# A change to a kernel

A Trainium2 kernel in raw Bass. Each change is traced through the code before it is run; then its result is given, and at the end why.

## The inputs

From the reference program:

~~~python
D_MODEL = 1024
BATCH = 1
SEQ = 256
DEPTH = 2
N_MIXERS = 2
N_MOBA = (DEPTH + 1) // 2
N_GDN = DEPTH // 2
MOBA_HEAD_DIM = 128
MOBA_HEADS = D_MODEL // MOBA_HEAD_DIM
MOBA_WIDTH = MOBA_HEADS * MOBA_HEAD_DIM
MOBA_BLOCK = 256
MOBA_TOP_K = 3
MOBA_Q_CHUNK = 64
MOBA_IN = 4 * MOBA_WIDTH
GDN_HEAD_DIM = 128
GDN_HEADS = D_MODEL // GDN_HEAD_DIM
GDN_WIDTH = GDN_HEADS * GDN_HEAD_DIM
GDN_CONV = 4
GDN_CHUNK = 64
GDN_IN = 4 * GDN_WIDTH + 2 * GDN_HEADS
DEEPNORM_ALPHA = (2.0 * DEPTH) ** 0.25
DEEPNORM_BETA = (8.0 * DEPTH) ** -0.25
LN_EPS = 1e-5
RMS_EPS = 1e-6
L2_EPS = 1e-6
ADA_INIT_SCALE = 0.1
NEG = -1e30
DEPTH_2 = 1
F32 = jnp.float32
EPS = 1e-6
MEM_LEN = 256
GRID_W = 64
CONV_W = 3
ML_HEADS = 4
ML_HEAD_DIM = 128
ML_WIDTH = ML_HEADS * ML_HEAD_DIM
ML_CHUNK = 64
NA_HEADS = 8
NA_HEAD_DIM = 64
NA_WIDTH = NA_HEADS * NA_HEAD_DIM
NA_WIN_ROWS_MAX = 8
NA_WIN_COLS = 16
XA_HEADS = 4
XA_HEAD_DIM = 128
XA_WIDTH = XA_HEADS * XA_HEAD_DIM
N_BRANCHES = 3
D_FF = 2816
def setup_inputs(seed=0):
    out = dict(first_inputs(seed))
    for name, value in second_inputs(seed + 1).items():
        if name != "x":
            out[name + "_2"] = value
    return out
def setup_inputs(seed=0):
    import zlib
    import numpy as np
    out = dict(_drawn_inputs(seed))
    spreads = {}
    factors = {'ln_g': 3.083,
     'gdn_norm_w': 25.836,
     'b_ml_igate_2': 64.0,
     'b_ml_conv_2': 21.582,
     'ml_norm_g_2': 19.131,
     'na_rpb_2': 28.637,
     'mem_norm_g_2': 8.0,
     'b_merge_gate_2': 8.0,
     'b_ffn_conv_2': 20.674,
     'ln_b': 4.091,
     'ffn_norm_g_2': 5.72}
    for name, (base, spread) in spreads.items():
        noise = np.random.default_rng([zlib.crc32(name.encode()), seed]).standard_normal(out[name].shape)
        drawn = base * np.exp(spread * noise) if base else spread * noise
        out[name] = __import__('jax').numpy.asarray(drawn.astype(out[name].dtype))
    for name, factor in factors.items():
        out[name] = (out[name] * factor).astype(out[name].dtype)
    return out
~~~

## The kernel

This version passes the check below. Parts that the changes do not touch are left out, as marked.

~~~python
from contextlib import ExitStack
import numpy as np
import concourse.bass as bass
from concourse import mybir
F32 = mybir.dt.float32
F32R = mybir.dt.float32r
ALU = mybir.AluOpType
ACT = mybir.ActivationFunctionType
X = mybir.AxisListType.X
P = 128
D = 1024
KT = D // P
S = 256
# ... lines 14 to 16 left out
LN_EPS = 1e-5
EPS = 1e-6
FF = 2816
# ... lines 20 to 28 stand in the diff
_n = 0
for _name, _count in STAGES:
# ... lines 31 to 36 stand in the diff
          ("merge_b", 24), ("ffn_norm", 8), ("ffn_conv", 66), ("ffn_conv_b", 22), ("final_norm", 8),
          ("a_log", 1), ("dt_bias", 1), ("b_ig", 1), ("b_fg", 1)]
PCOL = {}
# ... lines 40 to 45 left out
CCOL = {}
# ... lines 47 to 56 left out
def _program(nc, io, ctx):
    def sb(name, shape, dt=F32):
        return ctx.enter_context(nc.sbuf_tensor(name, shape, dt))
# ... lines 60 to 73 left out
    for kinds, order in turns.items():
        for kind in kinds:
            at = 0
# ... lines 77 to 80 left out
    def sem(name):
        name = shared.get(name, name)
        if name not in sems:
            sems[name] = ctx.enter_context(nc.semaphore(name))
# ... lines 85 to 91 stand in the diff
    in_lo = sb("in_lo", [P, FT, S], F32R)
    x_t = sb("x_t", [P, KT, S])
    proj = sb("proj", [P, 32, S])
    params = sb("params", [P, NPARAM])
    consts = sb("consts", [P, NCONST])
# ... lines 97 to 105 stand in the diff
    gcol = sb("gcol", [P, 2, 2, 8])
    gexp = sb("gexp", [P, 3, 8])
    mcol = sb("mcol", [P, 2, 2, ML_ROWS])
    small = sb("small", [P, 2, 16])
    work = sb("work", [P, 5 * 1024])
    memkv = sb("memkv", [P, 8, S])
    mem_vnat = sb("mem_vnat", [P, 2, 4 * P])
    ps = ctx.enter_context(nc.psum_tensor("ps", [P, 8, 512], F32))
# ... lines 114 to 119 stand in the diff
    lg = [area(2048, 2, S), area(2560, 2, S)]
    pt = area(3072, 2, S)
    gated = [area(3584, S), area(3840, S)]
    bias = [area(4096, 2, S), area(4608, 2, S)]
    cin = [area((S + 3) * u, S + 3) for u in range(GROUP)]
    fbuf = [area(2048 + 512 * u, 2, S) for u in range(2)]
# ... lines 126 to 136 left out
    ones = consts[:, CCOL["fw"]:CCOL["fw"] + P]
    def param(name, k=0, n=1, rows_=P):
        return params[0:rows_, PCOL[name] + k:PCOL[name] + k + n]
# ... lines 140 to 142 left out
    def half(bank, k):
        return ps[:, bank, k * S:(k + 1) * S]
# ... lines 145 to 151 stand in the diff
    @block.sync
    def _(sp):
        sp.dma_start(params[:], io["params"]).then_inc(sem("params_in"), 16)
        sp.dma_start(consts[:], io["consts"]).then_inc(sem("consts_in"), 16)
# ... lines 156 to 173 stand in the diff
    @block.tensor
    def _(pe):
        def project(name, a_hi, a_lo, first_in=0, width=S):
# ... lines 177 to 183 stand in the diff
                        for k in range(UNIT):
                            mm = pe.matmul(out, w[:, u, k * P:(k + 1) * P], a[:, first_in + k, :],
                                           start=(n == 0 and k == 0), stop=(n == 2 and k == UNIT - 1))
                    mm.then_inc(unit_done, 1)
        def split_mm(out, u, blocks, start, stop):
# ... lines 189 to 194 left out
        def sum_tiles(out, src, ready, name, tiles=KT):
# ... lines 196 to 199 left out
        def transposes(src, tiles, banks, name, per_bank=2):
            for t in range(tiles):
                bank = banks[(t // 2) % len(banks)]
                if t % 2 == 0 and t // 2 >= len(banks):
                    pe.wait_ge(*after(f"{name}_natural", t // 2 - len(banks) + 1))
                for c in range(2):
                    mm = pe.transpose(ps[:, bank, (t % 2) * S + c * P:(t % 2) * S + (c + 1) * P],
                                      src[:, t, c * P:(c + 1) * P], ident)
                if t % 2 == 1:
                    mm.then_inc(sem(f"{name}_turned"), 1)
        def attention(name, heads, q, k, v):
# ... lines 211 to 218 left out
            for h in range(heads):
# ... lines 220 to 232 left out
                for kt in range(2):
                    vh = v(h, kt)
                    m = vh.shape[-1]
# ... lines 236 to 251 stand in the diff
            if centred:
                sum_tiles(half(4, 0), x_t, f"{tag}_res", f"{tag}_sum")
# ... lines 254 to 268 left out
        for t in range(16):
# ... lines 270 to 272 left out
            pe.matmul(half(t % 4, 0), ones, gsq[:, t % 4, :], start=True, stop=True).then_inc(sem("gdn_sum"), 1)
# ... lines 274 to 394 left out
        for h in range(4):
            pe.wait_ge(*after("ml_hsq", h + 1))
            pe.matmul(half(h, 0), ones, gsq[:, h, :], start=True, stop=True).then_inc(sem("ml_hsum"), 1)
# ... lines 398 to 407 left out
        project("merge", in_hi, in_lo)
        pe.wait_ge(*after("in6m_lo", 4))
        pe.wait_ge(*after("na_out", 8))
        pe.wait_ge(*after("xa_out", 4))
        first = FIRST["branch"]
# ... lines 413 to 419 stand in the diff
                mm.then_inc(unit_done, 1)
        pe.wait_ge(*after("in7_lo", KT))
        project("w_out", in_hi, in_lo)
        norm_sums("ffn", False)
        pe.wait_ge(*after("in8_lo", KT))
        project("ffn_up", in_hi, in_lo)
        pe.wait_ge(*after("in9_lo", FT))
# ... lines 427 to 433 stand in the diff
                split_mm(ps[:, u // 3, 0:S], u % GROUP, blocks, u % 3 == 0, u % 3 == 2).then_inc(unit_done, 1)
        norm_sums("final", False)
    @block.scalar
    def _(act):
        act_in = [0]
        def link(ins):
# ... lines 440 to 462 stand in the diff
            return evac
        def split(tag, tiles, src, ready, ready_at, base=0):
            for k in range(tiles):
                act.wait_ge(*after(ready, ready_at(k)))
                act.copy(in_hi[:, base + k, :], src(k)).then_inc(sem(f"{tag}_hi"), 1)
        def squares(tag, src, ready=None):
            for k in range(KT):
                if ready:
                    act.wait_ge(*after(ready, k + 1))
                act.activation(sq[:, k, :], src[:, k, :], ACT.Square).then_inc(sem(f"{tag}_sq"), 1)
# ... lines 473 to 483 left out
        def gdn_out_root(act, h):
# ... lines 485 to 487 left out
            act.activation(rb[:, h % 4, :], half(h % 4, 0), ACT.Sqrt, bias=eps_col(EPS), scale=1.0 / P
                           ).then_inc(sem("gdn_rms"), 1)
        act.sem_inc(taken, GROUP)
# ... lines 491 to 503 stand in the diff
            for g in range(tiles // 2):
                act.wait_ge(*after(f"{name}_turned", g + 1))
                act.copy(dst[:, :, 2 * g * P:2 * (g + 1) * P].rearrange("p c (t d) -> p t c d", t=2),
                         ps[:, banks[g % len(banks)], :].rearrange("p (t c d) -> p t c d", t=2, c=2)
                         ).then_inc(sem(f"{name}_natural"), 1)
        def attention(name, heads, finish):
            for h in range(heads + 1):
# ... lines 511 to 519 left out
                if h < heads:
                    act.wait_ge(*after(f"{name}_turned_p", h + 1))
                    if h >= 1:
                        act.wait_ge(*after(f"{name}_pv", h))
                    act.copy(flat(pt), ps[:, 6, :]).then_inc(sem(f"{name}_pt"), 1)
        act.wait_ge(taken, all_taken("moba_in"))
        act.activation(proj[:, 24:32, :], proj[:, 24:32, :], ACT.Silu).then_inc(sem("moba_z"), 1)
        natural("moba_v", 8, (4, 5, 6, 7), vnat)
        def moba_finish(h):
# ... lines 529 to 535 stand in the diff
            root(tag, LN_EPS)
            for k in range(KT):
                act.wait_ge(*after(f"{tag}_scaled", k + 1))
                act.activation(x_t[:, k, :], sq[:, k, :], ACT.Identity, bias=param("ln_b", 8 * layer + k)
                               ).then_inc(sem(f"{tag}_x"), 1)
            if out_h:
                for k in range(KT):
                    act.wait_ge(*after(f"{tag}_x", k + 1))
                    act.activation(h_t[:, k, :], x_t[:, k, :], ACT.Identity, bias=mod[:, 1, k:k + 1],
                                   scale=mod[:, 1, 8 + k:9 + k]).then_inc(sem("h1"), 1)
        layer_norm("ln0", 0, True)
        split("in2", KT, lambda k: h_t[:, k, :], "h1", lambda k: k + 1)
        act.activation(gexp[0:8, 2, 0:1], param("a_log", 0, 1, 8), ACT.Exp).then_inc(sem("gdn_a"), 1)
# ... lines 549 to 554 left out
        def evac_conv(i, u):
            act.wait_ge(*after("conv_free", i * GROUP + (u + 1)))
            act.copy(cin[u][:, 3:3 + S], ps[:, u, 0:S])
            act.activation(proj[:, bass.ds(i * GROUP + u, 1), :], ps[:, u:u + 1, 0:S], ACT.Copy,
                           scale=params[:, bass.ds(i * GROUP + (PCOL["gdn_conv"] + 72 + u), 1)]).then_inc(taken, 1)
        project("gdn_in", evac_conv, groups=6)
        project("gdn_in", plain(proj), first_group=6, groups=2)
        act.wait_ge(taken, all_taken("gdn_in"))
# ... lines 563 to 567 left out
        act.copy(gcol[:].rearrange("p a b c -> p (a b c)"), ps[:, 6, 0:32]).then_inc(sem("gdn_col_done"), 1)
# ... lines 569 to 579 left out
        for g in range(4):
# ... lines 581 to 591 left out
            for m in range(2):
                h = 2 * g + m
                for c in range(2):
                    j = 2 * m + c
                    act.activation(kdg[:, j, :], ps[:, 2, j * P:(j + 1) * P], ACT.Copy,
                                   scale=gexp[:, c, h:h + 1]).then_inc(sem("gdn_kdg"), 1)
# ... lines 598 to 638 left out
        act.wait_ge(taken, all_taken("w_in"))
# ... lines 640 to 649 left out
        for h in range(4):
# ... lines 651 to 655 left out
            act.copy(flat(pt), ps[:, 6, :]).then_inc(sem("ml_pt"), 1)
            act.wait_ge(*after("ml_pv", h + 1))
            act.copy(proj[:, h, :], half(7, 0)).then_inc(sem("ml_h"), 1)
# ... lines 659 to 665 left out
        def high_of(name, base, h, rows_):
# ... lines 667 to 669 left out
            act.copy(in_hi[p0:p0 + rows_, base + t, :], ps[p0:p0 + rows_, 7, 0:S]).then_inc(sem(f"{name}_high"), 1)
# ... lines 671 to 673 left out
        def evac_gate(i, u):
            act.activation(proj[:, bass.ds(i * GROUP + u, 1), :], ps[:, u:u + 1, 0:S], ACT.Sigmoid,
                           bias=params[:, bass.ds(i * GROUP + (PCOL["merge_b"] + u), 1)]).then_inc(taken, 1)
        act.wait_ge(*after("in6m_lo", 4))
# ... lines 678 to 684 stand in the diff
        root("ffn", EPS)
        split("in8", KT, lambda k: h_t[:, k, :], "ffn_h", lambda k: k + 1)
        first = FIRST["ffn_up"]
        with act.Fori(0, COUNT["ffn_up"] // GROUP) as i:
            for m in range(2):
                act.wait_ge(unit_done, i * GROUP + (first + 2 * m + 1))
                act.wait_ge(*after("ffn_pair_free", i * 2 + (m + 1)))
                act.copy(cin[m][:, 1:1 + S], ps[:, 2 * m, 0:S]).then_inc(taken, 1)
# ... lines 693 to 702 stand in the diff
        split("in9", FT, lambda k: proj[:, k, :], "ffn_pair_free", lambda k: 2 + k + 1)
        first = FIRST["ffn_down"]
        for n in range(COUNT["ffn_down"]):
            if n % 3 == 2:
# ... lines 707 to 713 stand in the diff
    def _(dve):
        count = [0]
        def link(ins):
# ... lines 717 to 741 stand in the diff
                dve.tensor_tensor(in_lo[:, base + k, :], src(k), in_hi[:, base + k, :].bitcast(F32), ALU.subtract
                                  ).then_inc(sem(f"{tag}_lo"), 1)
        def h_tile(k):
            return h_t[:, k, :]
        for m in range(GROUP):
            link(dve.memset(cin[m], 0.0))
        link(dve.memset(small[:, 1, 14:15], EPS))
# ... lines 749 to 774 stand in the diff
                    dve.wait_ge(*after(f"{name}_scores", h + 1))
                    if h >= 2:
# ... lines 777 to 784 left out
                    for qt in range(2):
                        ins = dve.tensor_scalar(lg[h % 2][:, qt, :], lg[h % 2][:, qt, :], a[:, qt:qt + 1], None, ALU.mult)
                    ins.then_inc(sem(f"{name}_probs"), 1)
                if h >= 1:
                    finish(h - 1)
        def low_of(name, base, h, rows_):
# ... lines 791 to 793 left out
            dve.tensor_tensor(in_lo[p0:p0 + rows_, base + t, :], ps[p0:p0 + rows_, 7, 0:S],
                              in_hi[p0:p0 + rows_, base + t, :].bitcast(F32), ALU.subtract).then_inc(sem(f"{name}_out"), 1)
        def moba_logits(h):
            for qt in range(2):
                ins = dve.scalar_tensor_tensor(lg[h % 2][:, qt, :], half(4 + h % 2, qt), float(P) ** -0.5,
                                               strip("neg", qt), ALU.mult, ALU.add)
            ins.then_inc(sem("moba_logits"), 1)
        def moba_finish(h):
# ... lines 802 to 804 left out
            dve.tensor_tensor(gated[h % 2], half(7, 0), proj[:, 24 + h, :], ALU.mult).then_inc(sem("moba_out"), 1)
            dve.wait_ge(*after("in1_hi", h + 1))
            dve.tensor_tensor(in_lo[:, h, :], gated[h % 2], in_hi[:, h, :].bitcast(F32), ALU.subtract
# ... lines 808 to 815 stand in the diff
            for k in range(KT):
                dve.scalar_tensor_tensor(x_t[:, k, :], proj[:, k, :], mod[:, layer, 16 + k:17 + k], x_t[:, k, :],
                                         ALU.mult, ALU.add).then_inc(sem(f"{tag}_res"), 1)
            dve.wait_ge(*after(f"{tag}_sum", 1))
            link(dve.tensor_scalar(stat[:, 0, :], half(4, 0), 1.0 / D, None, ALU.mult))
# ... lines 821 to 825 left out
            for k in range(KT):
                dve.scalar_tensor_tensor(sq[:, k, :], x_t[:, k, :], param("ln_g", 8 * layer + k), stat[:, 1, :],
                                         ALU.mult, ALU.mult).then_inc(sem(f"{tag}_scaled"), 1)
        def rms(tag, src, dst, gain, done):
            dve.wait_ge(*after(f"{tag}_root", 1))
            link(dve.reciprocal(stat[:, 1, :], stat[:, 1, :]))
            for k in range(KT):
                dve.scalar_tensor_tensor(dst[:, k, :], src[:, k, :], param(gain, k), stat[:, 1, :],
                                         ALU.mult, ALU.mult).then_inc(sem(done), 1)
# ... lines 835 to 837 left out
        dve.tensor_scalar(x_t[:], x_t[:], ALPHA, None, ALU.mult).then_inc(sem("x_alpha"), 1)
        for m in range(GROUP):
            dve.memset(cin[m][:, 0:3], 0.0).then_inc(sem("edges"), 1)
# ... lines 841 to 847 left out
        for c in range(2):
            ins = dve.tensor_tensor_scan(rows[0:8, 2, c * P:(c + 1) * P], rows[0:8, 4, c * P:(c + 1) * P],
                                         rows[0:8, 0, c * P:(c + 1) * P], 0.0, ALU.add, ALU.add)
        ins.then_inc(sem("gdn_rows"), 1)
        def conv(i, u):
            first = FIRST["gdn_in"]
            dve.wait_ge(taken, i * GROUP + (GROUP + first + u + 1))
            tile = proj[:, bass.ds(i * GROUP + u, 1), :]
            for n, tap in enumerate((2, 1, 0)):
                if n:
                    dve.wait_ge(*after("conv_tap", i * 8 + (2 * u + n)))
                ins = dve.scalar_tensor_tensor(tile, cin[u][:, tap:tap + S].rearrange("p (a b) -> p a b", a=1),
                                               params[:, bass.ds(i * GROUP + (PCOL["gdn_conv"] + 24 * tap + u), 1)],
                                               tile, ALU.mult, ALU.add)
                ins.then_inc(sem("conv_tap") if n < 2 else sem("conv_free"), 1)
# ... lines 863 to 865 left out
        for t in range(16):
            dve.wait_ge(*after("gdn_len", t + 1))
            link(dve.reciprocal(rb[:, t % 4, :], rb[:, t % 4, :]))
            dve.scalar_tensor_tensor(proj[:, t, :], proj[:, t, :], float(P) ** -0.5 if t < 8 else 1.0, rb[:, t % 4, :],
                                     ALU.mult, ALU.mult).then_inc(sem("gdn_unit"), 1)
# ... lines 871 to 873 left out
        for g in range(4):
            dve.wait_ge(*after("gdn_bc", g + 1))
            dve.wait_ge(*after("gdn_qe", 2 * (g + 1)))
            for m in range(2):
# ... lines 878 to 881 left out
                for c in range(2):
                    ins = dve.tensor_scalar(dec[:, 2 * m + c, :], ps[:, m, c * P:(c + 1) * P], gcol[:, 0, c, h:h + 1],
# ... lines 884 to 941 left out
        for t in range(8):
            if t >= 4:
                dve.wait_ge(*after("ml_qk", t - 3))
            out, src = gsq[:, t % 4, :], proj[:, t, :]
# ... lines 946 to 954 left out
        for h in range(4):
            dve.wait_ge(*after("ml_scores", h + 1))
            for d in range(2):
                for qt in range(2):
                    r = h + 32 * d
                    ins = dve.tensor_scalar(eb[:, 2 * d + qt, :], half(5, d), mcol[:, 0, qt, r:r + 1], 0.0,
                                            ALU.subtract, ALU.min)
            ins.then_inc(sem("ml_diff"), 1)
# ... lines 963 to 978 left out
            for qt in range(2):
                link(dve.tensor_scalar(wsum[:, qt, :], eb[:, qt, :], den[:, qt:qt + 1], None, ALU.mult))
                dve.scalar_tensor_tensor(wsum[:, qt, :], eb[:, 2 + qt, :], den[:, 2 + qt:3 + qt], wsum[:, qt, :],
                                         ALU.mult, ALU.add).then_inc(sem("ml_w"), 1)
        dve.wait_ge(*after("ml_o", 1))
        for h in range(4):
# ... lines 985 to 988 left out
            dve.tensor_tensor(proj[:, h, :], proj[:, h, :], proj[:, 12 + h, :], ALU.mult).then_inc(sem("ml_rms"), 1)
        split("in6m", 4, lambda k: proj[:, k, :], base=8)
        def na_logits(h):
            dve.wait_ge(*after("na_bias", h + 1))
            dve.scalar_tensor_tensor(flat(lg[h % 2]), ps[:, 4 + h % 2, :], 64.0 ** -0.5, flat(bias[h % 2]),
                                     ALU.mult, ALU.add).then_inc(sem("na_logits"), 1)
# ... lines 995 to 1000 left out
        dve.wait_ge(taken, all_taken("merge"))
        first = FIRST["branch"]
        for n in range(COUNT["branch"]):
            b, u = divmod(n, GROUP)
            dve.wait_ge(unit_done, first + n + 1)
# ... lines 1006 to 1008 left out
            if b == 0:
                ins = dve.tensor_tensor(dst, gate, out, ALU.mult)
            else:
                ins = dve.tensor_tensor(gate, gate, out, ALU.mult)
            ins.then_inc(taken, 1)
            if b:
                dve.wait_ge(taken, all_taken("branch", n + 1))
# ... lines 1016 to 1022 stand in the diff
        for k in range(KT):
            dve.tensor_tensor(x_t[:, k, :], x_t[:, k, :], proj[:, k, :], ALU.add).then_inc(sem("ffn_res"), 1)
# ... lines 1025 to 1027 left out
        for m in range(2):
            dve.memset(cin[m][:, 0:1], 0.0).then_inc(sem("edges"), 1)
            dve.memset(cin[m][:, 1 + S:2 + S], 0.0).then_inc(sem("edges"), 1)
        dve.wait_ge(*after("edges", GROUP + 4))
        dve.sem_inc(sem("ffn_pair_free"), 2)
        first = FIRST["ffn_up"]
# ... lines 1034 to 1049 stand in the diff
                                  ).then_inc(sem("ffn_pair_free"), 1)
# ... lines 1051 to 1063 stand in the diff
            for m in range(2):
                pool.wait_ge(*after("gdn_qe", 2 * g + m + 1))
                ins = pool.tensor_tensor(qg[:, m, :], qg[:, m, :], proj[:, 2 * g + m, P:S], ALU.mult)
            ins.then_inc(sem("gdn_qg"), 1)
# ... lines 1068 to 1073 left out
            pool.sem_inc(sem("gdn_t"), 1)
            pool.wait_ge(*after("gdn_a0", g + 1))
            incl = consts[:, CCOL["bw"] + P:CCOL["bw"] + 2 * P].rearrange("p (a b) -> p a b", a=1).to_broadcast([P, 4, P])
            pool.tensor_tensor(aqk, aqk, incl, ALU.mult).then_inc(sem("gdn_aqk"), 1)
            pool.wait_ge(*after("gdn_lt", g + 1))
            for lv in range(LEVELS):
# ... lines 1080 to 1084 left out
                pool.tensor_tensor(ctm, lt, mask, ALU.mult).then_inc(sem("gdn_ct"), 1)
        pool.wait_ge(*after("in3_lo", KT))
        pool.dma_start(proj[:, 8:16, :], io["mem_t"]).then_inc(sem("mem_in"), 16)
# ... lines 1088 to 1094 left out
        for h in range(8):
            if h >= 2:
                pool.wait_ge(*after("na_logits", h - 1))
            pool.dma_start(bias[h % 2], io["na_bias"][h]).then_inc(sem("na_bias_in"), 16)
            pool.wait_ge(*after("na_bias_in", 16 * (h + 1)))
            mask = consts[:, CCOL["colmask"]:CCOL["colmask"] + S].rearrange("p (a b) -> p a b", a=1).to_broadcast([P, 2, S])
            pool.tensor_tensor(bias[h % 2], bias[h % 2], mask, ALU.add).then_inc(sem("na_bias"), 1)
def _constants():
    i, j = np.meshgrid(np.arange(P), np.arange(P), indexing="ij")
    one, zero = np.ones((P, P)), np.zeros((P, P))
    out = {
# ... lines 1106 to 1109 left out
        "level": np.hstack([(i // (2 * s) == j // (2 * s)) & ((i // s) % 2 == 0) & ((j // s) % 2 == 1)
                            for s in (2 ** n for n in range(LEVELS))]),
    }
    c, w = np.arange(64), 16
    start = np.clip(c - w // 2, 0, 64 - w)
# ... lines 1115 to 1124 stand in the diff
def _tiles(a):
    return np.ascontiguousarray(a.T.reshape(-1, P, S).transpose(1, 0, 2))
def _columns(v):
    return np.asarray(v).reshape(-1, P).T
# ... lines 1129 to 1133 left out
def kernel(**inputs):
    import concourse.bacc as bacc
    from concourse.bass_utils import run_bass_kernel_spmd
    t = {k: np.asarray(v) for k, v in inputs.items()}
# ... lines 1138 to 1159 stand in the diff
    gates = w_in[:, 2048:2064]
    wide = np.zeros((D, 2 * ML_ROWS), np.float32)
# ... lines 1162 to 1182 left out
    io = {n: nc.dram_tensor(f"in_{n}", v.shape, F32, kind="ExternalInput").ap() for n, v in a.items()}
    io["out"] = nc.dram_tensor("out_t", (P, KT, S), F32, kind="ExternalOutput").ap()
# ... lines 1185 to 1188 left out
~~~

## The check

Each version is built for the chip and then run in the instruction-level simulator with its race detector on. The run must end, and the outputs must be finite and agree with the reference within bounds. A version can fail by a data race, a semaphore race, a deadlock, NaN or inf, wrong values, a read of memory that it has not written, or a refusal by the build. The simulator fills memory that was never written with NaN and refuses most reads of bytes that still belong to an earlier tile.

## Change 1, to the kernel above

~~~diff
--- before.py
+++ after.py
@@ -20,9 +20,11 @@
 FT = FF // P
 UNIT = 8
 GROUP = 4
-RAW = 2
+PAIR = 2
+RAW = 4
+ADA = 48
 LEVELS = 7
-STAGES = [("ada0", 24), ("moba_in", 32), ("ada1", 24), ("moba_out", 8), ("gdn_in", 32), ("gdn_out", 8),
+STAGES = [("moba_in", 32), ("moba_out", 8), ("gdn_in", 32), ("gdn_out", 8),
           ("mem_kv", 8), ("w_in", 32), ("merge", 24), ("branch", 12), ("w_out", 8), ("ffn_up", 44),
           ("ffn_down", 24)]
 FIRST = {}
@@ -31,6 +33,8 @@
     FIRST[_name] = _n
     _n += _count
 UNITS = _n
+LOADED = {n: 16 + f + (32 if f else 0) for n, f in FIRST.items()}
+STRIDE = {n: 8 if n == "moba_in" else 4 for n in FIRST}
 COUNT = dict(STAGES)
 PARAMS = [("c", 8), ("ada_b", 48), ("ln_g", 16), ("ln_b", 16), ("gdn_conv", 96), ("gdn_norm", 1),
           ("ml_conv", 24), ("ml_conv_b", 8), ("ml_norm", 4), ("mix_norm", 8), ("mem_norm", 8),
@@ -85,7 +89,7 @@
         return sems[name]
     def after(name, n):
         return sem(name), n + start.get(name, 0)
-    raw = sb("raw", [P, RAW, GROUP * UNIT * P])
+    raw = sb("raw", [P, RAW, PAIR * UNIT * P])
     w_hi = sb("w_hi", [P, GROUP, UNIT * P], F32R)
     w_lo = sb("w_lo", [P, GROUP, UNIT * P], F32R)
     in_hi = sb("in_hi", [P, FT, S], F32R)
@@ -97,9 +101,6 @@
     gdn_wg = sb("gdn_wg", [P, KT, 16])
     ml_wg = sb("ml_wg", [P, KT, 2 * ML_ROWS])
     cs = sb("cs", [P, KT])
-    cs_hi = sb("cs_hi", [P, KT, 2], F32R)
-    cs_lo = sb("cs_lo", [P, KT, 2], F32R)
-    mod2 = sb("mod2", [P, 24, 2])
     mod = sb("mod", [P, 2, 24])
     stat = sb("stat", [P, 2, S])
     rows = sb("rows", [ML_ROWS, 6, S])
@@ -114,6 +115,7 @@
     def area(at, *shape, of=work):
         v = of[:, at:at + int(np.prod(shape))]
         return v.rearrange("p (a b) -> p a b", a=shape[0]) if len(shape) == 2 else v
+    acc = area(0, 4, D)
     sq = area(0, KT, S)
     h_t = area(2048, KT, S)
     vnat = area(0, 2, D)
@@ -145,7 +147,7 @@
     def flat(t):
         return t.rearrange("p a b -> p (a b)")
     loaded, hi_done, lo_done, unit_done, taken = (sem(n) for n in
-        ("group_loaded", "unit_hi", "unit_lo", "unit_multiplied", "bank_taken"))
+        ("pair_loaded", "unit_hi", "unit_lo", "unit_multiplied", "bank_taken"))
     def all_taken(name, n=None):
         return GROUP + FIRST[name] + (COUNT[name] if n is None else n)
     block = ctx.enter_context(nc.Block())
@@ -156,18 +158,39 @@
         sp.dma_start(x_t[:], io["x_t"]).then_inc(sem("x_in"), 16)
         sp.dma_start(gdn_wg[:], io["gdn_wg"]).then_inc(sem("gate_w_in"), 16)
         sp.dma_start(ml_wg[:], io["ml_wg"]).then_inc(sem("gate_w_in"), 16)
-        g = 0
-        for name, units in STAGES:
-            for j in range(units // GROUP):
-                if g >= RAW:
-                    sp.wait_ge(lo_done, GROUP * (g - RAW + 1))
-                sp.dma_start(raw[:, g % RAW, :], io[name][j]).then_inc(sem(f"slot_in{g % RAW}"), 16)
-                if g >= 1:
-                    sp.wait_ge(*after(f"slot_in{(g - 1) % RAW}", 16 * ((g - 1) // RAW + 1)))
-                    sp.sem_inc(loaded, 1)
-                g += 1
-        sp.wait_ge(*after(f"slot_in{(g - 1) % RAW}", 16 * ((g - 1) // RAW + 1)))
-        sp.sem_inc(loaded, 1)
+        def load(g, src, i=None):
+            at = 0 if i is None else i
+            if i is not None or g >= RAW:
+                sp.wait_ge(lo_done, at * RAW * PAIR + PAIR * (g - RAW + 1))
+            sp.dma_start(raw[:, g % RAW, :], src).then_inc(sem(f"slot_in{g % RAW}"), 16)
+            if i is not None or g >= 2:
+                sp.wait_ge(sem(f"slot_in{(g - 2) % RAW}"), at * 16 + 16 * ((g - 2) // RAW + 1))
+                sp.sem_inc(loaded, 1)
+        def load_stage(name, first, count):
+            g = LOADED[name] // PAIR + first
+            if count % RAW == 0 and g % RAW == 0 and count > RAW:
+                with sp.Fori(0, count // RAW) as i:
+                    for c in range(RAW):
+                        load(g + c, io[name][bass.ds(i * RAW + (first + c), 1)].rearrange("a p n -> (a p) n"), i)
+            else:
+                for c in range(count):
+                    load(g + c, io[name][first + c])
+        for g in range(8):
+            load(g, io["ada"][g])
+        with sp.Fori(0, 8) as i:
+            for c in range(RAW):
+                src, first = (io["moba_in"], c) if c < 2 else (io["ada"], 6 + c)
+                load(8 + c, src[bass.ds(i * 2 + first, 1)].rearrange("a p n -> (a p) n"), i)
+        for name, units in STAGES[1:]:
+            pairs = units // PAIR
+            head = -(LOADED[name] // PAIR) % RAW if pairs > 2 * RAW else 0
+            load_stage(name, 0, head)
+            load_stage(name, head, (pairs - head) // RAW * RAW)
+            done = head + (pairs - head) // RAW * RAW
+            load_stage(name, done, pairs - done)
+        for g in (138, 139):
+            sp.wait_ge(sem(f"slot_in{g % RAW}"), 16 * (g // RAW + 1))
+            sp.sem_inc(loaded, 1)
         sp.wait_ge(*after("final_done", KT))
         sp.dma_start(io["out"], proj[:, 0:KT, :]).then_inc(sem("out_stored"), 16)
         sp.wait_ge(*after("out_stored", 16))
@@ -177,7 +200,7 @@
             first = FIRST[name]
             with pe.Fori(0, COUNT[name] // GROUP) as i:
                 for u in range(GROUP):
-                    pe.wait_ge(lo_done, i * GROUP + (first + u + 1))
+                    pe.wait_ge(lo_done, i * STRIDE[name] + (LOADED[name] + u + 1))
                     pe.wait_ge(taken, i * GROUP + (first + u + 1))
                     out = ps[:, u, 0:width]
                     for n, (w, a) in enumerate(((w_hi, a_hi), (w_hi, a_lo), (w_lo, a_hi))):
@@ -236,16 +259,25 @@
                     p0 = 64 * (h % 2) if m == 64 else 0
                     mm = pe.matmul(ps[p0:p0 + m, 7, 0:S], vh, pt[:, kt, :], start=(kt == 0), stop=(kt == 1))
                 mm.then_inc(sem(f"{name}_pv"), 1)
-        pe.wait_ge(*after("cs_split", 2))
-        project("ada0", cs_hi, cs_lo, 0, 2)
+        def add_partitions(chunks, name):
+            for c in range(chunks):
+                for n in range(KT):
+                    mm = pe.matmul(ps[:, 7, c * KT + n:c * KT + n + 1], acc[:, c, n * P:(n + 1) * P], ones[:, 0:1],
+                                   start=True, stop=True)
+            mm.then_inc(sem(name), 1)
+        pe.wait_ge(*after("consts_in", 16))
+        pe.wait_ge(lo_done, 16)
+        add_partitions(2, "mod_first")
         pe.wait_ge(*after("in0_lo", KT))
         project("moba_in", in_hi, in_lo)
+        pe.wait_ge(lo_done, LOADED["moba_out"] - GROUP)
+        add_partitions(4, "mod_rest")
         pe.wait_ge(taken, all_taken("moba_in"))
-        transposes(proj[:, 16:24, :], 8, (4, 5, 6, 7), "moba_v")
+        transposes(proj[:, 16:24, :], 8, (4, 5, 6), "moba_v")
         pe.wait_ge(*after("moba_v_natural", 4))
+        pe.wait_ge(*after("mod_read", 1))
         attention("moba", 8, lambda h: proj[:, h, :], lambda h: proj[:, 8 + h, :],
                   lambda h, kt: vnat[:, kt, h * P:(h + 1) * P])
-        project("ada1", cs_hi, cs_lo, 0, 2)
         pe.wait_ge(*after("in1_lo", KT))
         project("moba_out", in_hi, in_lo)
         def norm_sums(tag, centred):
@@ -413,7 +445,7 @@
         for i in range(3):
             for u in range(GROUP):
                 n = first + GROUP * i + u
-                pe.wait_ge(lo_done, n + 1)
+                pe.wait_ge(lo_done, LOADED["branch"] + GROUP * i + u + 1)
                 pe.wait_ge(taken, n + 1)
                 for t in range(2):
                     mm = split_mm(half(u, t), u, [(4 * t + k, 8 + 4 * i + k) for k in range(4)], True, True)
@@ -427,7 +459,7 @@
         first = FIRST["ffn_down"]
         with pe.Fori(0, 2) as i:
             for u in range(12):
-                pe.wait_ge(lo_done, i * 12 + (first + u + 1))
+                pe.wait_ge(lo_done, i * 12 + (LOADED["ffn_down"] + u + 1))
                 if u % 3 == 0:
                     pe.wait_ge(taken, i * 4 + (first + u // 3 + 1))
                 blocks = [(b, 8 * (u % 3) + b) for b in range(UNIT if u % 3 < 2 else FT - 2 * UNIT)]
@@ -440,23 +472,28 @@
             act_in[0] += 1
             ins.then_inc(sem("act_chain"), 1)
             act.wait_ge(*after("act_chain", act_in[0]))
-        def high(n, u):
-            act.wait_ge(loaded, n // GROUP + 1)
-            if not isinstance(n, int) or n >= GROUP:
-                act.wait_ge(unit_done, n - (GROUP - 1))
-            slot = (n // GROUP) % RAW
-            act.copy(w_hi[:, u, :], raw[:, slot, u * UNIT * P:(u + 1) * UNIT * P]).then_inc(hi_done, 1)
-        def project(name, evac, per=1, first_group=0, groups=None):
+        def high_part(r, u, i=None, stride=0):
+            c = slice((r % PAIR) * UNIT * P, (r % PAIR + 1) * UNIT * P)
+            if i is None:
+                act.wait_ge(loaded, r // PAIR + 1)
+                src = raw[:, (r // PAIR) % RAW, c]
+            else:
+                act.wait_ge(loaded, i * (stride // PAIR) + (r // PAIR + 1))
+                slot = (i * (stride // PAIR) + r // PAIR) % RAW
+                src = raw[:, bass.ds(slot, 1), c].rearrange("p a b -> p (a b)")
+            act.copy(w_hi[:, u, :], src).then_inc(hi_done, 1)
+        def high(name, n):
+            if FIRST[name] + n >= GROUP:
+                act.wait_ge(unit_done, FIRST[name] + n - GROUP + 1)
+            high_part(LOADED[name] + n, n % GROUP)
+        def project(name, evac, first_group=0, groups=None):
             first = FIRST[name]
             groups = COUNT[name] // GROUP if groups is None else groups
             with act.Fori(first_group, first_group + groups) as i:
                 for u in range(GROUP):
                     act.wait_ge(unit_done, i * GROUP + (first + u + 1))
                     evac(i, u)
-                    act.wait_ge(loaded, i + (first // GROUP + 2))
-                    slot = (i + (first // GROUP + 1)) % RAW
-                    act.copy(w_hi[:, u, :], raw[:, bass.ds(slot, 1), u * UNIT * P:(u + 1) * UNIT * P]
-                             .rearrange("p a b -> p (a b)")).then_inc(hi_done, 1)
+                    high_part(LOADED[name] + STRIDE[name] + u, u, i, STRIDE[name])
         def plain(dst):
             def evac(i, u):
                 act.copy(dst[:, bass.ds(i * GROUP + u, 1), :], ps[:, u:u + 1, 0:S]).then_inc(taken, 1)
@@ -491,13 +528,8 @@
         act.wait_ge(*after("params_in", 16))
         act.activation(cs[:], param("c", 0, 8), ACT.Silu).then_inc(sem("cs_ready"), 1)
         act.wait_ge(*after("cs_ready", 1))
-        for r in range(2):
-            act.copy(cs_hi[:, :, r:r + 1], cs[:].rearrange("p (k a) -> p k a", a=1)).then_inc(sem("cs_high"), 1)
         for n in range(GROUP):
-            high(n, n)
-        def evac_mod(i, u):
-            act.copy(mod2[:, bass.ds(i * GROUP + u, 1), :], ps[:, u:u + 1, 0:2]).then_inc(taken, 1)
-        project("ada0", evac_mod)
+            high("moba_in", n)
         split("in0", KT, lambda k: h_t[:, k, :], "h0", lambda k: k + 1)
         project("moba_in", plain(proj))
         def natural(name, tiles, banks, dst):
@@ -529,7 +561,6 @@
             act.wait_ge(*after("moba_out", h + 1))
             act.copy(in_hi[:, h, :], gated[h % 2]).then_inc(sem("in1_hi"), 1)
         attention("moba", 8, moba_finish)
-        project("ada1", evac_mod)
         project("moba_out", plain(proj))
         def layer_norm(tag, layer, out_h):
             squares(tag, x_t, f"{tag}_centred")
@@ -678,7 +709,7 @@
         project("merge", evac_gate)
         act.wait_ge(taken, all_taken("merge"))
         for n in range(COUNT["branch"]):
-            high(FIRST["branch"] + n + GROUP, n % GROUP)
+            high("branch", n + GROUP)
         split("in7", KT, lambda k: h_t[:, k, :], "merged", lambda k: 9 + k // 2)
         project("w_out", plain(proj))
         squares("ffn", x_t, "ffn_res")
@@ -693,10 +724,7 @@
                 act.wait_ge(unit_done, i * GROUP + (first + 2 * m + 2))
                 act.copy(fbuf[m][:, 1, :], ps[:, 2 * m + 1, 0:S]).then_inc(taken, 1)
                 for u in (2 * m, 2 * m + 1):
-                    act.wait_ge(loaded, i + (first // GROUP + 2))
-                    slot = (i + (first // GROUP + 1)) % RAW
-                    act.copy(w_hi[:, u, :], raw[:, bass.ds(slot, 1), u * UNIT * P:(u + 1) * UNIT * P]
-                             .rearrange("p a b -> p (a b)")).then_inc(hi_done, 1)
+                    high_part(LOADED["ffn_up"] + GROUP + u, u, i, GROUP)
                 act.wait_ge(*after("ffn_conv", i * 6 + (3 * m + 3)))
                 act.activation(fbuf[m][:, 0, :], fbuf[m][:, 0, :], ACT.Gelu_apprx_tanh,
                                bias=params[:, bass.ds(i * 2 + (PCOL["ffn_conv_b"] + m), 1)]).then_inc(sem("ffn_gelu"), 1)
@@ -707,7 +735,7 @@
                 act.wait_ge(unit_done, first + n + 1)
                 act.copy(proj[:, 22 + n // 3, :], ps[:, (n // 3) % 4, 0:S]).then_inc(taken, 1)
             if first + n + GROUP < UNITS:
-                high(first + n + GROUP, n % GROUP)
+                high("ffn_down", n + GROUP)
         squares("final", x_t, "final_res")
         root("final", EPS)
     @block.vector
@@ -717,25 +745,27 @@
             count[0] += 1
             ins.then_inc(sem("dve_chain"), 1)
             dve.wait_ge(*after("dve_chain", count[0]))
-        def low_copy(u, slot):
-            src = raw[:, slot, u * UNIT * P:(u + 1) * UNIT * P]
-            if len(src.shape) == 3:
-                src = src.rearrange("p a b -> p (a b)")
+        def unit_at(r, i=None, stride=0):
+            c = slice((r % PAIR) * UNIT * P, (r % PAIR + 1) * UNIT * P)
+            if i is None:
+                return raw[:, (r // PAIR) % RAW, c]
+            slot = (i * (stride // PAIR) + r // PAIR) % RAW
+            return raw[:, bass.ds(slot, 1), c].rearrange("p a b -> p (a b)")
+        def low_part(src, u):
             dve.tensor_tensor(w_lo[:, u, :], src, w_hi[:, u, :].bitcast(F32), ALU.subtract).then_inc(lo_done, 1)
-        def low(n):
-            dve.wait_ge(hi_done, n + 1)
-            low_copy(n % GROUP, (n // GROUP) % RAW)
-        def low_in_loop(first, i, u):
-            dve.wait_ge(hi_done, i * GROUP + (first + u + GROUP + 1))
-            low_copy(u, bass.ds((i + (first // GROUP + 1)) % RAW, 1))
+        def low(name, n):
+            dve.wait_ge(hi_done, FIRST[name] + n + 1)
+            low_part(unit_at(LOADED[name] + n), n % GROUP)
+        def low_in_loop(name, i, u):
+            dve.wait_ge(hi_done, i * GROUP + (FIRST[name] + u + GROUP + 1))
+            low_part(unit_at(LOADED[name] + STRIDE[name] + u, i, STRIDE[name]), u)
         def project(name, before=None, first_group=0, groups=None):
-            first = FIRST[name]
             groups = COUNT[name] // GROUP if groups is None else groups
             with dve.Fori(first_group, first_group + groups) as i:
                 for u in range(GROUP):
                     if before:
                         before(i, u)
-                    low_in_loop(first, i, u)
+                    low_in_loop(name, i, u)
         def split(tag, tiles, src, base=0):
             for k in range(tiles):
                 dve.wait_ge(*after(f"{tag}_hi", k + 1))
@@ -749,26 +779,46 @@
         link(dve.memset(small[:, 1, 15:16], LN_EPS))
         dve.memset(rows[:], 0.0).then_inc(sem("rows_zero"), 1)
         dve.sem_inc(sem("conv_free"), GROUP)
-        dve.wait_ge(*after("cs_high", 2))
-        for r in range(2):
-            dve.tensor_tensor(cs_lo[:, :, r:r + 1], cs[:].rearrange("p (k a) -> p k a", a=1),
-                              cs_hi[:, :, r:r + 1].bitcast(F32), ALU.subtract).then_inc(sem("cs_split"), 1)
+        dve.wait_ge(*after("cs_ready", 1))
+        for t in range(16):
+            c, k = divmod(t, KT)
+            dve.wait_ge(loaded, t // PAIR + 1)
+            if k == 0:
+                ins = dve.tensor_scalar(acc[:, c, :], unit_at(t), cs[:, 0:1], None, ALU.mult)
+            else:
+                dve.wait_ge(lo_done, t)
+                ins = dve.scalar_tensor_tensor(acc[:, c, :], unit_at(t), cs[:, k:k + 1], acc[:, c, :],
+                                               ALU.mult, ALU.add)
+            ins.then_inc(lo_done, 1)
         for n in range(GROUP):
-            low(n)
-        def modulation(layer, name):
-            dve.wait_ge(taken, all_taken(name))
-            link(dve.tensor_tensor(mod[:, layer:layer + 1, :].rearrange("p a b -> p b a"), mod2[:, :, 0:1],
-                                   param("ada_b", 24 * layer, 24).rearrange("p (b a) -> p b a", a=1), ALU.add))
-            link(dve.tensor_scalar(mod[:, layer, 8:16], mod[:, layer, 8:16], 1.0, None, ALU.add))
-        project("ada0")
-        modulation(0, "ada0")
+            low("moba_in", n)
+        def modulation(at, chunks, name):
+            flat_mod, one_plus = mod[:].rearrange("p a b -> p (a b)"), KT if at == 0 else 4 * KT
+            dve.wait_ge(*after(name, 1))
+            link(dve.tensor_tensor(flat_mod[:, KT * at:KT * (at + chunks)], ps[:, 7, 0:KT * chunks],
+                                   param("ada_b", KT * at, KT * chunks), ALU.add))
+            scale = flat_mod[:, one_plus:one_plus + KT]
+            link(dve.tensor_scalar(scale, scale, 1.0, None, ALU.add))
+        modulation(0, 2, "mod_first")
         dve.wait_ge(*after("x_in", 16))
         for k in range(KT):
             dve.tensor_scalar(h_t[:, k, :], x_t[:, k, :], mod[:, 0, 8 + k:9 + k], mod[:, 0, k:k + 1], ALU.mult, ALU.add
                               ).then_inc(sem("h0"), 1)
         split("in0", KT, h_tile)
         dve.tensor_scalar(x_t[:], x_t[:], ALPHA, None, ALU.mult).then_inc(sem("x_alpha"), 1)
-        project("moba_in")
+        dve.wait_ge(*after("acc_zero", 1))
+        with dve.Fori(0, 8) as i:
+            for u in range(GROUP):
+                r = LOADED["moba_in"] + GROUP + u
+                dve.wait_ge(loaded, i * (8 // PAIR) + (r // PAIR + 1))
+                dve.wait_ge(lo_done, i * 8 + r)
+                a = acc[:, bass.ds(i // 2, 1), :].rearrange("p a b -> p (a b)")
+                dve.scalar_tensor_tensor(a, unit_at(r, i, 8), cs[:, bass.ds((i % 2) * GROUP + u, 1)], a,
+                                         ALU.mult, ALU.add).then_inc(lo_done, 1)
+            for u in range(GROUP):
+                low_in_loop("moba_in", i, u)
+        modulation(2, 4, "mod_rest")
+        dve.sem_inc(sem("mod_read"), 1)
         def attention(name, heads, logits, finish):
             for h in range(heads + 1):
                 if h < heads:
@@ -808,8 +858,6 @@
                               ).then_inc(sem("in1_lo"), 1)
         dve.wait_ge(*after("moba_z", 1))
         attention("moba", 8, moba_logits, moba_finish)
-        project("ada1")
-        modulation(1, "ada1")
         project("moba_out")
         def layer_norm(tag, layer, name):
             dve.wait_ge(taken, all_taken(name))
@@ -1016,7 +1064,7 @@
                 ins = dve.tensor_tensor(dst, dst, gate, ALU.add).then_inc(sem("merged"), 1)
             else:
                 dve.sem_inc(sem("merged"), 1)
-            low(first + n + GROUP)
+            low("branch", n + GROUP)
         split("in7", KT, h_tile)
         project("w_out")
         dve.wait_ge(taken, all_taken("w_out"))
@@ -1034,16 +1082,16 @@
         with dve.Fori(0, COUNT["ffn_up"] // GROUP) as i:
             for m in range(2):
                 dve.wait_ge(taken, i * GROUP + (GROUP + first + 2 * m + 1))
-                acc = fbuf[m][:, 0, :]
+                conved = fbuf[m][:, 0, :]
                 def tap(t):
                     return params[:, bass.ds(i * 2 + (PCOL["ffn_conv"] + FT * t + m), 1)]
-                dve.tensor_scalar(acc, cin[m][:, 0:S], tap(0), None, ALU.mult).then_inc(sem("ffn_conv"), 1)
+                dve.tensor_scalar(conved, cin[m][:, 0:S], tap(0), None, ALU.mult).then_inc(sem("ffn_conv"), 1)
                 for t in (1, 2):
                     dve.wait_ge(*after("ffn_conv", i * 6 + (3 * m + t)))
-                    dve.scalar_tensor_tensor(acc, cin[m][:, t:t + S], tap(t), acc, ALU.mult, ALU.add
+                    dve.scalar_tensor_tensor(conved, cin[m][:, t:t + S], tap(t), conved, ALU.mult, ALU.add
                                              ).then_inc(sem("ffn_conv"), 1)
                 for u in (2 * m, 2 * m + 1):
-                    low_in_loop(first, i, u)
+                    low_in_loop("ffn_up", i, u)
                 dve.wait_ge(*after("ffn_gelu", i * 2 + (m + 1)))
                 dve.wait_ge(taken, i * GROUP + (GROUP + first + 2 * m + 2))
                 dve.tensor_tensor(proj[:, bass.ds(i * 2 + m, 1), :], fbuf[m][:, 0:1, :], fbuf[m][:, 1:2, :], ALU.mult
@@ -1051,13 +1099,15 @@
         split("in9", FT, lambda k: proj[:, k, :])
         first = FIRST["ffn_down"]
         for n in range(COUNT["ffn_down"] - GROUP):
-            low(first + n + GROUP)
+            low("ffn_down", n + GROUP)
         for k in range(KT):
             dve.wait_ge(taken, GROUP + first + k + 1)
             dve.tensor_tensor(x_t[:, k, :], x_t[:, k, :], proj[:, 22 + k, :], ALU.add).then_inc(sem("final_res"), 1)
         rms("final", x_t, proj, "final_norm", "final_done")
     @block.gpsimd
     def _(pool):
+        pool.wait_ge(*after("in0_lo", KT))
+        pool.memset(acc[:], 0.0).then_inc(sem("acc_zero"), 1)
         pool.wait_ge(*after("consts_in", 16))
         pool.wait_ge(*after("gdn_unit", 16))
         for g in range(4):
@@ -1115,10 +1165,10 @@
     ok = (c[None, :] >= start[:, None]) & (c[None, :] < start[:, None] + w)
     out["colmask"] = np.tile(np.where(ok, 0.0, NEG), (2, 4))
     return np.ascontiguousarray(np.hstack([out[n] for n, _ in CONSTS]).astype(np.float32))
-def _groups(blocks):
+def _pairs(blocks):
     u = blocks.shape[0]
-    return np.ascontiguousarray(blocks.reshape(u // GROUP, GROUP * UNIT, P, P).transpose(0, 2, 1, 3)
-                                .reshape(u // GROUP, P, GROUP * UNIT * P))
+    return np.ascontiguousarray(blocks.reshape(u // PAIR, PAIR * UNIT, P, P).transpose(0, 2, 1, 3)
+                                .reshape(u // PAIR, P, PAIR * UNIT * P))
 def _by_output(w):
     n = w.shape[1] // P
     return w.reshape(KT, P, n, P).transpose(2, 0, 1, 3)
@@ -1138,22 +1188,24 @@
     a = {}
     w_in = t["w_in_2"][0]
     gdn = t["gdn_w_in"][0]
-    a["ada0"], a["ada1"] = (_groups(_by_output(t["ada_w"][n])) for n in range(2))
-    a["moba_in"] = _groups(_by_output(t["moba_w_in"][0]))
-    a["moba_out"] = _groups(_by_output(t["moba_w_out"][0]))
-    a["gdn_in"] = _groups(_by_output(gdn[:, :4096]))
-    a["gdn_out"] = _groups(_by_output(t["gdn_w_out"][0]))
-    a["mem_kv"] = _groups(_by_output(t["w_mem_kv_2"][0]))
-    a["w_in"] = _groups(_by_output(np.concatenate([w_in[:, :2048], w_in[:, 2064:4112]], 1)))
-    a["merge"] = _groups(_by_output(w_in[:, 4112:]))
-    a["branch"] = _groups(np.concatenate([
+    a["ada"] = np.ascontiguousarray(t["ada_w"].reshape(2, KT, P, 3, D).transpose(0, 3, 1, 2, 4)
+                                    .reshape(ADA // PAIR, PAIR, P, D).transpose(0, 2, 1, 3)
+                                    .reshape(ADA // PAIR, P, PAIR * D))
+    a["moba_in"] = _pairs(_by_output(t["moba_w_in"][0]))
+    a["moba_out"] = _pairs(_by_output(t["moba_w_out"][0]))
+    a["gdn_in"] = _pairs(_by_output(gdn[:, :4096]))
+    a["gdn_out"] = _pairs(_by_output(t["gdn_w_out"][0]))
+    a["mem_kv"] = _pairs(_by_output(t["w_mem_kv_2"][0]))
+    a["w_in"] = _pairs(_by_output(np.concatenate([w_in[:, :2048], w_in[:, 2064:4112]], 1)))
+    a["merge"] = _pairs(_by_output(w_in[:, 4112:]))
+    a["branch"] = _pairs(np.concatenate([
         t[n][0].reshape(4, P, 8, P).transpose(2, 0, 1, 3).reshape(4, 8, P, P)
         for n in ("w_br_ml_2", "w_br_na_2", "w_br_xa_2")]))
-    a["w_out"] = _groups(_by_output(t["w_out_2"][0]))
+    a["w_out"] = _pairs(_by_output(t["w_out_2"][0]))
     up = _by_output(t["w_ffn_up_2"][0])
-    a["ffn_up"] = _groups(np.stack([up[:FT], up[FT:]], 1).reshape(2 * FT, KT, P, P))
+    a["ffn_up"] = _pairs(np.stack([up[:FT], up[FT:]], 1).reshape(2 * FT, KT, P, P))
     down = t["w_ffn_down_2"][0].reshape(FT, P, KT, P).transpose(2, 0, 1, 3)
-    a["ffn_down"] = _groups(np.concatenate([down, np.zeros((KT, 2, P, P), np.float32)], 1).reshape(24, UNIT, P, P))
+    a["ffn_down"] = _pairs(np.concatenate([down, np.zeros((KT, 2, P, P), np.float32)], 1).reshape(24, UNIT, P, P))
     a["x_t"] = _tiles(t["x"][0])
     a["mem_t"] = _tiles(t["mem_2"][0])
     a["gdn_wg"] = np.ascontiguousarray(gdn[:, 4096:].reshape(KT, P, 16).transpose(1, 0, 2))
~~~

### Trace

1. Hunks in order:
- Constants: PAIR=2, RAW=4. `ada` leaves STAGES; new LOADED and STRIDE.
- `raw` becomes four slots of 2 units. `cs_hi`, `cs_lo`, `mod2` go. `acc` is laid over `work` columns 0..4095.
- SP: `load`, `load_stage`, an interleaved loop, and loaded signals two pairs late.
- PE: lo_done targets move to LOADED. `add_partitions` writes bank 7. The moba_v transposes use banks (4, 5, 6), and `mod_read` is waited on.
- ACT: `high_part`, `high`, `project` are reindexed and the ada stages removed.
- DVE: ada units accumulate into `acc`, `modulation` reads bank 7, and `low` is reindexed. `acc` in the FFN is renamed `conved`.
- Pool: `acc` memset after in0_lo, signalling acc_zero.
- Host: `_pairs`, and the `ada` array.

2. Numbering. FIRST: moba_in 0, moba_out 32, gdn_in 40, ..., ffn_down 208, UNITS 232. LOADED: moba_in 16, moba_out 16+32+32=80, gdn_in 88, ..., ffn_down 256; the end is 280 units, 140 pairs. The tail loop over 138 and 139 matches.

3. SP interleave. Pairs 0..7 are ada units 0..15. Trip i then loads pairs 8+4i..11+4i: two of moba_in, then two of ada. In raw units, moba_in has 16+8i..19+8i and ada has 20+8i..23+8i. At i=0 these are 16..19 and 20..23; at i=3, 40..43 and 44..47; at i=7, 72..75 and 76..79. The ada index `i * 2 + 6 + c` ends at 14+9=23, inside 24 pairs.

4. Slot reuse. Pair g waits lo_done >= 2*(g-3), which is the end of pair g-4 on the same slot. At i=0, g=8 that is 10; at i=7, g=11+28=39, it is 72, matching 2*36. The slot_in wait for pair 6 is 32, its second fill. Each slot has one DMA in flight, because the refill needs lo_done, which needs loaded, which needs that slot's full count. The new waits use `sem(...)` without `after`; any start offset lies in omitted lines 60 to 80, so that point is left open.

5. Could the late signal deadlock? Announcing pair p needs load p+2, hence lo_done >= 2*(p-1), meaning pair p-2 consumed. ACT's unit 24 (pair 12) needs lo_done 22, that is ada units 20 and 21, which DVE takes without ACT. Those need pair 10, hence lo_done 18, from the initial lows. No cycle appears.

6. First accumulation. DVE takes t=0..15, chunk t//8, k=t%8. `dve.wait_ge(lo_done, t)` separates each add from the previous write of the same `acc` row, which the Trainium skill's Vector engine page calls for, since the DRAIN alone does not make a same-engine read after write safe. The cin memsets under `acc` are linked first. PE's `lo_done, 16` covers all sixteen. The matmul uses `acc` as stationary [128,128] and one column of ones, giving a [128,1] output; each has start and stop, so nothing accumulates across columns. `modulation(0, 2)` adds 1 to columns 8..15, the scale.

7. Zeroing. Pool waits in0_lo 8, which follows the h_t reads by ACT (in0_hi) and DVE, and follows mod_first, so PE's first reads are done. DVE waits acc_zero before adding. This closes.

8. Second accumulation, run by hand. `r = LOADED["moba_in"] + GROUP + u` is 20+u, plus 8i. At i=0 the adds take lo_done from 20 to 24, then the lows take it to 28. At i=3 the adds go 44 to 48, the lows to 52. At i=6 the adds go 68 to 72, the lows 72 to 76. At i=7 the adds go 76 to 80, and the lows, which are moba_out's first group, to 84. Row i//2 and column (i%2)*4+u are right: trip 7 adds k=4..7 into row 3.

9. PE before `add_partitions(4, "mod_rest")`: does its wait cover those adds? The line is `pe.wait_ge(lo_done, LOADED["moba_out"] - GROUP)`, that is 80-4=76. From step 8, lo_done is 76 at the end of trip 6, before any add of trip 7. The last four writes of `acc[:, 3, :]` carry lo_done from 76 to 80. PE's preceding project at i=7, u=3 also waits 56+16+3+1=76, so it adds nothing. Its taken waits go to ACT evacuations of earlier units, and ACT's trip 6 copies need only lows and loads up to unit 75. The in0_lo wait is older still. So no edge leads from DVE's adds of units 76..79 to PE's read of row 3, and none leads back from PE's read to those adds, as DVE waits only loaded and lo_done there. A read and four writes of `acc` row 3 are unordered.

10. Would the overlap really occur? The adds need pairs 38 and 39, which arrive after the moba_in pairs 36 and 37 that PE is already using, and each add covers 1024 fp32 elements. PE may finish its 96 matmuls first or later; either way nothing orders them, and layer 1's gate would be at risk of missing terms.

11. Bank 7 and moba_v. PE now uses `transposes(..., (4, 5, 6), "moba_v")`, but ACT's line `natural("moba_v", 8, (4, 5, 6, 7), vnat)` lies outside every hunk and stays. At group g=3, PE writes bank `banks[3 % 3]` = 4 after natural reaches 1. ACT, at turned 4, reads `banks[3 % 4]` = 7. Bank 7 then holds 32 columns of sums; no printed line has written its other 480 columns before. So `vnat` tiles 6 and 7 get the wrong bank, mostly unwritten data. ACT's read of bank 7 is also unordered with DVE's `modulation(2, 4)` read of it, and the skill's PSUM page counts two reading engines on one bank and quadrant as a collision.

12. Remaining places. `mod_read` is incremented after the linked modulation, and PE waits for it before attention reuses bank 7. Does DVE reach it without PE attention? Yes. Attention's lg and pt overwrite `acc` only after mod_rest; vnat's natural copies overwrite rows 0 and 1 after PE's transposes, which follow add_partitions in matmul order. The branch target 192+4i+u+1 and ffn_down target 256+12i+u+1 agree with raw order. Host chunk order (layer, chunk, k) matches columns 16..47, with the scale at 32..39.

13. Weighing. Two faults stand: the wait of 76 where the adds end at 80, and the ACT bank list that disagrees with PE. The first is met earlier, at mod_rest before any moba_v transpose, and is unordered on every schedule. The second would give an unwritten PSUM read or NaN a little later, and itself brings a bank conflict. The forecast is a data race on `acc` between DVE and PE; an unwritten read of bank 7 is the next candidate.

Verdict before the run: it fails with a data race (chance of passing: 3 in 100).

### Result

The version failed with a data race.

~~~text
RaceCondition: Single-core race (core 0)
READ(work) without proper synchronization with prior op WRITE(work) which is DVE instruction #106, but this READ is only synchronized with DVE instructions through #102.
Prior Instruction I-5834 : DVE TensorScalarPtr out=[dt.float32@work_set:R[DVE_tmp_5795][[5120, 128], [1, 1024]]] in=[dt.float32@raw_set+7168:[[8192, 128], [1, 1024]], dt.float32@cs_set:R[DVE_tmp_5839][[8, 128], [1, 1]], dt.float32@work_set:R[DVE_tmp_5795][[5120, 128], [1, 1024]]] op0=AluOpType.mult reverse0=False op1=AluOpType.add reverse1=False apply_transpose=False is_tensor_scalar_addr=False is_scalar_tensor_tensor=True is_tensor_tensor_scan=False negate_second_output=False  update:S[unit_lo]++1
Current Instruction I-743 :  PE Matmult out=[dt.float32@ps_set+3608:[[4096, 128], [1, 1]]] in=[dt.float32@consts_set+128:[[2432, 128], [1, 1]], dt.float32@work_set+3072:[[5120, 128], [1, 128]]] start_tensor_calc=True stop_tensor_calc=True tile_size=(128, 128) tile_position=(0, 0) 
~~~

## Trying a fix

Step 9 found this: `work_set+3072` is row 3 of `acc`, `ps_set+3608` is bank 7 column 24, and DVE #103 to #106 are the adds beyond #102. PE's wait of 76 must become 80. Step 11's stale bank list in ACT's `natural` call is mended too.

~~~diff
--- before.py
+++ after.py
@@ -271,5 +271,5 @@
         pe.wait_ge(*after("in0_lo", KT))
         project("moba_in", in_hi, in_lo)
-        pe.wait_ge(lo_done, LOADED["moba_out"] - GROUP)
+        pe.wait_ge(lo_done, LOADED["moba_out"])
         add_partitions(4, "mod_rest")
         pe.wait_ge(taken, all_taken("moba_in"))
@@ -557,5 +557,5 @@
         act.wait_ge(taken, all_taken("moba_in"))
         act.activation(proj[:, 24:32, :], proj[:, 24:32, :], ACT.Silu).then_inc(sem("moba_z"), 1)
-        natural("moba_v", 8, (4, 5, 6, 7), vnat)
+        natural("moba_v", 8, (4, 5, 6), vnat)
         def moba_finish(h):
             act.wait_ge(*after("moba_out", h + 1))
~~~

A count of 80 covers the adds of raw units 76 to 79. It is reachable: pair 39 is announced once load 41 has seen `lo_done` 76, and none of those adds waits for PE's sums. Both engines then use bank 4 for the fourth `moba_v` group, leaving bank 7 to `modulation`. The remaining risks are start offsets in left-out lines, which the `slot_in` waits now bypass, and a later fault hidden by this one; both look small. Chance of passing: 85 in 100.

The patched version passed the check.

The run confirms that both edits together build, end and agree with the reference; the patched version was not run on a chip. The wait cures the race with no more order than the adds need. The bank edit was not tested alone. "PE's wait of 76 must become 80" is too strong: 84 would also cover the adds, since the four lows up to it do not need `mod_rest`. The forecast's doubt about start offsets rests on left-out lines.

## Why change 1 failed

Deciding rule, from the message and the code: a read of accumulated data must be ordered after the writer's last write, here by a wait that counts that write's increment. Before the change no `acc` for the modulation lay over `work`: `ada1` went through `project`, and DVE read `mod2` after waiting on `taken`. A chip could meet this race: by the Trainium skill's overview, engines run in parallel and meet only through semaphores. Layer 1's gate could then lose its last terms; that timing was not run.

The trace in hindsight. Step 9 decided it, with step 8's count. Step 10's question of which engine arrives first stays open for a chip.

The second fault, in step 11, is real in the code. The patched version does not have it, as PE and ACT now name the same three banks. The first run stopped earlier, so how it would have been reported was not run.

Step 4's doubt about `sem(...)` without `after` rested on left-out lines. The patched version keeps those waits and passed, which settles it for the simulator only.

To carry over. When accumulating writes join a counted stream, recount the semaphore after the last trip's writes and compare it with the reader's wait. When a producer's bank list changes, check the consumer's list outside the diff's hunks.
